# Vector engine's SiLU steps for the GLA output gate rescheduled over the attention slots, with the reciprocal done in two column halves

A Trainium2 kernel in raw Bass, reviewed for correctness before it was run.

## The reference

~~~python
import math
import jax, jax.numpy as jnp
from jax import lax
import numpy as np
D_MODEL = 1024
BATCH = 1
SEQ = 512
DEPTH = 1
D_FF = 2816
FOX_HEADS = 8
FOX_HEAD_DIM = 64
FOX_WIDTH = FOX_HEADS * FOX_HEAD_DIM
Q_BLOCK = 128
GLA_HEADS = 4
GLA_DK = 64
GLA_DV = 128
GLA_KEY_WIDTH = GLA_HEADS * GLA_DK
GLA_VAL_WIDTH = GLA_HEADS * GLA_DV
GLA_GATE_RANK = 16
GLA_TAU = 16.0
GLA_CHUNK = 64
NORM_EPS = 1e-6
IN_SPLITS = [FOX_WIDTH, FOX_WIDTH, FOX_WIDTH, FOX_HEADS,
             GLA_KEY_WIDTH, GLA_KEY_WIDTH, GLA_VAL_WIDTH, GLA_GATE_RANK, GLA_VAL_WIDTH,
             D_MODEL, D_MODEL]
D_IN = sum(IN_SPLITS)
IN_OFFSETS = [sum(IN_SPLITS[:i + 1]) for i in range(len(IN_SPLITS) - 1)]
kernel_name = "hybrid_fox_gla_gated_macaron"
def rmsnorm(x, g):
    xf = x.astype(jnp.float32)
    y = xf * lax.rsqrt(jnp.mean(xf * xf, axis=-1, keepdims=True) + NORM_EPS)
    return (y * g.astype(jnp.float32)).astype(x.dtype)
def swiglu(x, w_gate, w_up, w_down):
    return (jax.nn.silu(x @ w_gate) * (x @ w_up)) @ w_down
def forgetting_attention(q, k, v, log_f):
    B, S, H, Dh = q.shape
    c = jnp.cumsum(log_f, axis=1).transpose(0, 2, 1)
    scale = Dh ** -0.5
    qf, kf = q.astype(jnp.float32), k.astype(jnp.float32)
    outs = []
    for i in range(S // Q_BLOCK):
        q0 = i * Q_BLOCK
        kend = q0 + Q_BLOCK
        s = jnp.einsum('bqhd,bkhd->bhqk', qf[:, q0:kend], kf[:, :kend]) * scale
        bias = c[:, :, q0:kend, None] - c[:, :, None, :kend]
        mask = (q0 + jnp.arange(Q_BLOCK))[:, None] >= jnp.arange(kend)[None, :]
        s = jnp.where(mask, s + bias, -jnp.inf)
        p = jax.nn.softmax(s, axis=-1)
        outs.append(jnp.einsum('bhqk,bkhd->bqhd', p.astype(v.dtype), v[:, :kend]))
    return jnp.concatenate(outs, axis=1)
def gla_chunked(q, k, v, log_a):
    B, S, H, Dk = q.shape
    Dv = v.shape[-1]
    N, C = S // GLA_CHUNK, GLA_CHUNK
    def to_chunks(t):
        return t.astype(jnp.float32).reshape(B, N, C, H, t.shape[-1]).transpose(0, 3, 1, 2, 4)
    qc = to_chunks(q) * (Dk ** -0.5)
    kc, vc, gc = to_chunks(k), to_chunks(v), to_chunks(log_a)
    b = jnp.cumsum(gc, axis=3)
    b_last = b[:, :, :, -1:, :]
    q_in = qc * jnp.exp(b)
    k_in = kc * jnp.exp(-b)
    k_st = kc * jnp.exp(b_last - b)
    tril = jnp.tril(jnp.ones((C, C), dtype=bool))
    attn = jnp.where(tril, jnp.einsum('bhncd,bhnsd->bhncs', q_in, k_in), 0.0)
    o_intra = jnp.einsum('bhncs,bhnsv->bhncv', attn, vc)
    kv = jnp.einsum('bhnsd,bhnsv->bhndv', k_st, vc)
    decay = jnp.exp(b_last[:, :, :, 0, :])
    def step(state, inp):
        d, kvn = inp
        return d[..., None] * state + kvn, state
    s0 = jnp.zeros((B, H, Dk, Dv), jnp.float32)
    _, s_prev = lax.scan(step, s0, (jnp.moveaxis(decay, 2, 0), jnp.moveaxis(kv, 2, 0)))
    s_prev = jnp.moveaxis(s_prev, 0, 2)
    o = o_intra + jnp.einsum('bhncd,bhndv->bhncv', q_in, s_prev)
    return o.transpose(0, 2, 3, 1, 4).reshape(B, S, H, Dv).astype(v.dtype)
def hybrid_mixer(u, w_in, b_forget, w_alpha_up, b_alpha, gla_norm_g,
                 w_branch_fox, w_branch_gla, w_out):
    B, S, _ = u.shape
    z = u @ w_in
    (fq, fk, fv, f_logit, gq, gk, gv, a_lr, g_r, gate_fox, gate_gla) = jnp.split(z, IN_OFFSETS, axis=-1)
    log_f = jax.nn.log_sigmoid((f_logit + b_forget).astype(jnp.float32))
    o_fox = forgetting_attention(fq.reshape(B, S, FOX_HEADS, FOX_HEAD_DIM),
                                 fk.reshape(B, S, FOX_HEADS, FOX_HEAD_DIM),
                                 fv.reshape(B, S, FOX_HEADS, FOX_HEAD_DIM), log_f)
    o_fox = o_fox.reshape(B, S, FOX_WIDTH)
    log_a = jax.nn.log_sigmoid((a_lr @ w_alpha_up + b_alpha).astype(jnp.float32)) / GLA_TAU
    o_gla = gla_chunked(gq.reshape(B, S, GLA_HEADS, GLA_DK),
                        gk.reshape(B, S, GLA_HEADS, GLA_DK),
                        gv.reshape(B, S, GLA_HEADS, GLA_DV),
                        log_a.reshape(B, S, GLA_HEADS, GLA_DK))
    o_gla = rmsnorm(o_gla, gla_norm_g.reshape(GLA_HEADS, GLA_DV)).reshape(B, S, GLA_VAL_WIDTH)
    o_gla = o_gla * jax.nn.silu(g_r)
    y = jax.nn.sigmoid(gate_fox) * (o_fox @ w_branch_fox) + jax.nn.sigmoid(gate_gla) * (o_gla @ w_branch_gla)
    return y @ w_out
def setup_inputs(seed: int = 0) -> dict:
    key = jax.random.key(seed)
    ks = jax.random.split(key, 24)
    L = DEPTH
    def w(k, shape, fan_in):
        return jax.random.normal(k, shape, jnp.float32) * fan_in ** -0.5
    def gain(k, n):
        return 1.0 + 0.05 * jax.random.normal(k, (L, n), jnp.float32)
    return {
        "x": jax.random.normal(ks[0], (BATCH, SEQ, D_MODEL), jnp.float32),
        "ffn1_pre_g": gain(ks[1], D_MODEL),
        "ffn1_w_gate": w(ks[2], (L, D_MODEL, D_FF), D_MODEL),
        "ffn1_w_up": w(ks[3], (L, D_MODEL, D_FF), D_MODEL),
        "ffn1_w_down": w(ks[4], (L, D_FF, D_MODEL), D_FF),
        "ffn1_post_g": gain(ks[5], D_MODEL),
        "mix_pre_g": gain(ks[6], D_MODEL),
        "w_in": w(ks[7], (L, D_MODEL, D_IN), D_MODEL),
        "b_forget": 0.1 * jax.random.normal(ks[8], (L, FOX_HEADS), jnp.float32),
        "w_alpha_up": w(ks[9], (L, GLA_GATE_RANK, GLA_KEY_WIDTH), GLA_GATE_RANK),
        "b_alpha": 0.1 * jax.random.normal(ks[10], (L, GLA_KEY_WIDTH), jnp.float32),
        "gla_norm_g": gain(ks[11], GLA_VAL_WIDTH),
        "w_branch_fox": w(ks[12], (L, FOX_WIDTH, D_MODEL), FOX_WIDTH),
        "w_branch_gla": w(ks[13], (L, GLA_VAL_WIDTH, D_MODEL), GLA_VAL_WIDTH),
        "w_out": w(ks[14], (L, D_MODEL, D_MODEL), D_MODEL),
        "mix_post_g": gain(ks[15], D_MODEL),
        "ffn2_pre_g": gain(ks[16], D_MODEL),
        "ffn2_w_gate": w(ks[17], (L, D_MODEL, D_FF), D_MODEL),
        "ffn2_w_up": w(ks[18], (L, D_MODEL, D_FF), D_MODEL),
        "ffn2_w_down": w(ks[19], (L, D_FF, D_MODEL), D_FF),
        "ffn2_post_g": gain(ks[20], D_MODEL),
    }
def reference(x, ffn1_pre_g, ffn1_w_gate, ffn1_w_up, ffn1_w_down, ffn1_post_g,
              mix_pre_g, w_in, b_forget, w_alpha_up, b_alpha, gla_norm_g,
              w_branch_fox, w_branch_gla, w_out, mix_post_g,
              ffn2_pre_g, ffn2_w_gate, ffn2_w_up, ffn2_w_down, ffn2_post_g):
    h = x
    for l in range(DEPTH):
        f1 = swiglu(rmsnorm(h, ffn1_pre_g[l]), ffn1_w_gate[l], ffn1_w_up[l], ffn1_w_down[l])
        h = h + 0.5 * rmsnorm(f1, ffn1_post_g[l])
        m = hybrid_mixer(rmsnorm(h, mix_pre_g[l]), w_in[l], b_forget[l], w_alpha_up[l],
                         b_alpha[l], gla_norm_g[l], w_branch_fox[l], w_branch_gla[l], w_out[l])
        h = h + rmsnorm(m, mix_post_g[l])
        f2 = swiglu(rmsnorm(h, ffn2_pre_g[l]), ffn2_w_gate[l], ffn2_w_up[l], ffn2_w_down[l])
        h = h + 0.5 * rmsnorm(f2, ffn2_post_g[l])
    return h
_drawn_inputs = setup_inputs
def setup_inputs(seed=0):
    import zlib
    import numpy as np
    out = dict(_drawn_inputs(seed))
    spreads = {}
    factors = {'ffn2_post_g': 3.743}
    for name, (base, spread) in spreads.items():
        noise = np.random.default_rng([zlib.crc32(name.encode()), seed]).standard_normal(out[name].shape)
        drawn = base * np.exp(spread * noise) if base else spread * noise
        out[name] = __import__('jax').numpy.asarray(drawn.astype(out[name].dtype))
    for name, factor in factors.items():
        out[name] = (out[name] * factor).astype(out[name].dtype)
    return out
~~~

## The kernel before

This version passed the check below.

Parts that the change does not touch are left out, as marked.

~~~python
from contextlib import ExitStack
import concourse.bass as bass
from concourse import mybir
F32 = mybir.dt.float32
F32R = mybir.dt.float32r
ACT = mybir.ActivationFunctionType
ALU = mybir.AluOpType
AX = mybir.AxisListType
P = 128
N = 512
D = 1024
FF = 2816
KD, KF, TT = D // P, FF // P, N // P
HALF = D // 2
UNIT = 1024
SLOTS = 4
EPS = 1e-6
FOX_H, FOX_D = 8, 64
GLA_H, GLA_DK, GLA_DV, CHUNK = 4, 64, 128, 64
RANK, TAU = 16, 16.0
NCH = N // CHUNK
widths = [FOX_H * FOX_D] * 3 + [FOX_H, GLA_H * GLA_DK, GLA_H * GLA_DK, GLA_H * GLA_DV, RANK, GLA_H * GLA_DV, D, D]
(C_FQ, C_FK, C_FV, C_FL, C_GQ, C_GK, C_GV, C_AL, C_GR, C_GF, C_GG) = [sum(widths[:i]) for i in range(11)]
SMALL = 48
ALR = 32
FFN_UNITS = 2 * KF + KF
U_FFN1 = 0
U_MIX = U_FFN1 + FFN_UNITS
(U_SMALL, U_FK, U_FQ, U_FV, U_GV, U_GQ, U_GK, U_GR, U_GATE, U_OUT, U_FFN2) = [
    U_MIX + x for x in (0, 1, 5, 9, 13, 17, 19, 21, 25, 49, 57)]
INPUT = U_GQ - U_MIX
FV_BANKS, GV_BANKS = (1, 2, 3, 4), (0, 5, 6, 7)
B_S, B_PT, B_OT, B_FILL, B_GLA = (1, 2), (3, 7), 0, 4, (5, 6)
U_END = U_FFN2 + FFN_UNITS
CROWS = 96 + FOX_H
MASKED = -1e30
T_Q, T_K, T_V, T_GV, T_GQ, T_GK, T_KST = 0, 4, 8, 12, 16, 18, 20
T_OG = (T_GK, T_GQ, T_GK + 1, T_GQ + 1)
T_GR = (T_Q, T_Q + 1, T_K, T_K + 1)
# ... lines 40 to 44 left out
TILES = 2
PAIRS = 2
def macaron_layer(nc, x, g1pre, w1g, w1u, w1d, g1post, gmpre, w_in, b_forget, w_alpha, b_alpha,
                  gla_g, w_bf, w_bg, w_out, gmpost, g2pre, w2g, w2u, w2d, g2post, out):
    with ExitStack() as ctx:
        def sb(name, shape, dt=F32):
            return ctx.enter_context(nc.sbuf_tensor(name, shape, dt))
        def sem(name):
            return ctx.enter_context(nc.semaphore(name))
# ... lines 54 to 61 left out
        arena = sb("arena", [P, KF, N])
        og_hi = sb("og_hi", [P, GLA_H, N], F32R)
        og_lo = sb("og_lo", [P, GLA_H, N], F32R)
        of_hi, of_lo = a_hi, a_lo
        scr = sb("scr", [P, 7 * 1024])
# ... lines 67 to 78 left out
        small = scr[:, 6144:6656]
        gr_exp = small
        fsum = scr[:, 6656:7168]
        w_al = scr[:, 6656:6656 + 2 * P]
        msq = scr[:, 4096:6144].rearrange("p (h n) -> p h n", h=GLA_H)
        sig = scr[:, 0:2048].rearrange("p (b n) -> p b n", b=4)
        part = scr[:, 2048:4096].rearrange("p (b n) -> p b n", b=4)
# ... lines 86 to 97 left out
        bias_alpha = sb("bias_alpha", [P, 2])
        gn = sb("gn", [P, GLA_H])
        ms_post = sb("ms_post", [P, 12])
        ms_pre = sb("ms_pre", [P, 12])
# ... lines 102 to 109 left out
        bank = ctx.enter_context(nc.psum_tensor("bank", [P, 8, HALF], F32))
# ... lines 111 to 116 left out
        a_hi_ready, a_lo_ready = sem("a_hi_ready"), sem("a_lo_ready")
        silu_ready, hidden_ready = sem("silu_ready"), sem("hidden_ready")
        y_done, post_ms, post_ve, post_rstd = sem("y_done"), sem("post_ms"), sem("post_ve"), sem("post_rstd")
        y_scaled, h_new = sem("y_scaled"), sem("h_new")
        pre_ms, pre_ve, pre_rstd = sem("pre_ms"), sem("pre_ve"), sem("pre_rstd")
        normed_ready, uT_ready, uT_hi, uT_lo = sem("normed_ready"), sem("uT_ready"), sem("uT_hi"), sem("uT_lo")
        consts, const_step = sem("consts"), sem("const_step")
        evac = sem("evac")
        z_ready, z_out = sem("z_ready"), sem("z_out")
        f_act, f_dve, c_ready, bias_set = sem("f_act"), sem("f_dve"), sem("c_ready"), sem("bias_set")
        a_act, a_dve = sem("a_act"), sem("a_dve")
        scores_ready, max_ready, exp_done = sem("scores_ready"), sem("max_ready"), sem("exp_done")
        rinv_ready, probs_ready, pt_ready, pt_copied, pv_done = (
            sem("rinv_ready"), sem("probs_ready"), sem("pt_ready"), sem("pt_copied"), sem("pv_done"))
        fox_hi, fox_lo, fox_used = sem("fox_hi"), sem("fox_lo"), sem("fox_used")
        kst_ready, kst_copied = sem("kst_ready"), sem("kst_copied")
        attn_ready, attn_copied, attn_masked = sem("attn_ready"), sem("attn_copied"), sem("attn_masked")
        intra_zeroed = sem("intra_zeroed")
        kv_ready, state_ready = sem("kv_ready"), sem("state_ready")
        o_ready, sq_ready, gms_ready, gla_act, on_ready = (
            sem("o_ready"), sem("sq_ready"), sem("gms_ready"), sem("gla_act"), sem("on_ready"))
        ms_out, og_ready = sem("ms_out"), sem("og_ready")
        gr_e, gr_step, gr_ready = sem("gr_e"), sem("gr_step"), sem("gr_ready")
        og_raw, og_hi_ready = sem("og_raw"), sem("og_hi_ready")
        og_lo_ready, merged = sem("og_lo_ready"), sem("merged")
        gate_sig, gate_mul = sem("gate_sig"), sem("gate_mul")
        out_done = sem("out_done")
        steps = [(hh, qb) for hh in range(FOX_H) for qb in range(TT)]
        NS = len(steps)
        gla_steps = [("kst", 0), ("kst", 1)]
        for j in range(2):
            gla_steps += [("attn", 2 * j), ("attn", 2 * j + 1), ("kv", 2 * j), ("kv", 2 * j + 1),
                          ("o", 2 * j), ("ms", 2 * j), ("o", 2 * j + 1), ("ms", 2 * j + 1)]
        cum = scr[:, 2048:2560]
        def feature_bank(u):
            for first, banks in ((U_FK, (1, 2, 3, 4)), (U_FQ, (5, 6, 7, 0))):
                if first <= u < first + len(banks):
                    return banks[u - first]
        def y_tile(t):
            return bank[:, 2 * t:2 * t + 2, :]
        def uT_psum(t):
            return bank[:, 2 * t:2 * t + 2, :].rearrange("p b (k n) -> p (b k) n", k=KD // 2)
        def gain(g):
            return g.rearrange("(o n) -> o n", o=1).to_broadcast([P, D])
        gla_slots = {17: (0, 1), 18: (2, 3), 19: (4, 5), 22: (6,), 23: (7, 8), 24: (9, 10), 25: (11, 12),
                     26: (13,), 29: (14,), 30: (15, 16), 31: (17,)}
        gated_slots = {25: 0, 26: 1, 31: 2, 35: 3}
        SLOTS_B = NS + 4
        FILL = {}
        for f in range(8):
            k = 0
            for n, count in enumerate((3, 3, 2) if f < 7 else (1, 1, 1, 1, 2, 2)):
                FILL[4 * f + n] = (f, range(k, k + count))
                k += count
        FILLED = {4 * f + 3 if f < 7 else 34: f for f in range(8)}
        def gbank(g):
            return bank[:, B_GLA[g % 2], :]
        plain = {}
        for first, count, col in ((U_FK, 4, C_FK), (U_FQ, 4, C_FQ), (U_GQ, 2, C_GQ), (U_GK, 2, C_GK), (U_GR, 4, C_GR)):
            for m in range(count):
                plain[first + m] = col + m * P
        def kmajor(w, cols):
            return w[:, cols].rearrange("(k p) c -> p k c", p=P)
        block = ctx.enter_context(nc.Block())
        @block.sync
        def _(sp):
            def free(u, i=0):
                sp.wait_ge(lo_ready, i + (u - SLOTS + 1))
            def load(u, src, dst=None, i=0):
                free(u, i)
                dst = raw[:, slot(u), :] if dst is None else dst
                sp.dma_start(dst, src).then_inc(raw_in[slot(u)], 16)
            def tiles(u):
                return raw[:, slot(u), :].rearrange("p (k c) -> p k c", k=KD)
            def first_load(j):
                f = j // 2 * P
                sp.dma_start(tiles(j), kmajor((w1g, w1u)[j % 2], slice(f, f + P))).then_inc(raw_in[slot(j)], 16)
            def ffn_loads(u0, wg, wu, wd, peel):
                with sp.Fori(peel // 4, KF // 2) as i:
                    for j in range(4):
                        w = (wg, wu)[j % 2]
                        load(u0 + j, kmajor(w, bass.ds(i * 2 * P + (j // 2) * P, P)), tiles(u0 + j), i * 4)
                with sp.Fori(0, KF // 4) as i:
                    for j in range(4):
                        load(u0 + 2 * KF + j, wd[bass.ds(i * 4 * P + j * P, P), :], None, i * 4)
                for k in range(KF // 4 * 4, KF):
                    load(u0 + 2 * KF + k, wd[k * P:(k + 1) * P, :])
            for t in range(TT):
                sp.dma_start(h[:, t, :], x[t * P:(t + 1) * P, :]).then_inc(x_in[t], 16)
                if t:
                    first_load(t - 1)
            first_load(TT - 1)
            ffn_loads(U_FFN1, w1g, w1u, w1d, SLOTS)
            free(U_SMALL)
            st = raw[:, slot(U_SMALL), 0:KD * SMALL].rearrange("p (k c) -> p k c", k=KD)
            sp.dma_start(st[:, :, 0:FOX_H], kmajor(w_in, slice(C_FL, C_FL + FOX_H))).then_inc(raw_in[slot(U_SMALL)], 16)
            sp.dma_start(st[:, :, ALR:ALR + RANK], kmajor(w_in, slice(C_AL, C_AL + RANK))).then_inc(second_in[0], 16)
            for u in range(U_FK, U_GATE):
                if u == U_FK + 3:
                    sp.wait_ge(y_scaled, TT)
                    sp.dma_start(w_al[ALR:ALR + RANK, :], w_alpha).then_inc(w_al_in, 16)
                if u in plain:
                    load(u, kmajor(w_in, slice(plain[u], plain[u] + P)), tiles(u))
                else:
                    first, col = (U_FV, C_FV) if u < U_GV else (U_GV, C_GV)
                    k = 2 * (u - first)
                    load(u, w_in[k * P:(k + 2) * P, col:col + N].rearrange("(k p) c -> p k c", p=P),
                         raw[:, slot(u), :].rearrange("p (k c) -> p k c", k=2))
            with sp.Fori(0, KD // 4) as i:
                for m in range(4):
                    u = U_GATE + 3 * m
# ... lines 228 to 248 left out
        def _(act):
# ... lines 250 to 253 left out
            for dst, src in consts_dma:
                act.dma_start(dst, src, allow_slow_non_contiguous=True).then_inc(const_in, 16)
            def split(u, i=0, per=0, second=None):
                act.wait_ge(raw_in[slot(u)], i * (16 * per // SLOTS) + arrivals(u))
                if second is not None:
                    act.wait_ge(*second)
                if not isinstance(i, int) or u + per * i >= SLOTS:
# ... lines 261 to 288 left out
            def boundary(b, u_next, small_next=False):
# ... lines 290 to 298 left out
                uT_evac(q, 0)
                split(u_next, second=(second_in[0], 16) if small_next else None)
                uT_evac(q + 1, 1)
                post_sq(r + 3, 3, half)
# ... lines 303 to 347 left out
            for s in range(INPUT):
# ... lines 349 to 388 left out
                split(v + 4)
            for sl in range(SLOTS_B):
                if sl in FILLED:
                    f = FILLED[sl]
                    v = U_GQ + f
                    tile, scale = ((T_GQ + f, GLA_DK ** -0.5) if v < U_GK else (T_GK + v - U_GK, 1.0) if v < U_GR
                                   else (T_GR[v - U_GR], 1.0))
                    act.wait_ge(unit_used, v + 1)
                    if v >= U_GR:
# ... lines 398 to 408 left out
                if 2 <= sl < NS + 2:
# ... lines 410 to 414 left out
                    nc.scalar.activation(probsT[:, s % 2, 0:kend], bank[:, B_PT[s % 2], 0:kend],
                                         ACT.Copy).then_inc(pt_copied, 1)
                if sl >= 10 and (sl - 10) % 8 == 0:
                    p = (sl - 10) // 8
                    act.wait_ge(pv_done, 8 * p + 8)
                    nc.scalar.activation(of_hi[:, p, :], bank[:, B_OT, :], ACT.Copy).then_inc(fox_hi, 1)
                if sl == 9:
                    act.wait_ge(a_dve, 5)
                    nc.scalar.activation(ga, gb, ACT.Exp, scale=-1.0 / TAU).then_inc(a_act, 1)
                if sl in FILLED:
                    if v >= U_GR:
                        act.wait_ge(evac, 18 + f)
                        if v > U_GR:
                            act.wait_ge(gr_ready, v - U_GR)
                        nc.scalar.activation(gr_exp, arena[:, tile, :], ACT.Exp, scale=-1.0).then_inc(gr_e, 1)
                    split(v + 4, second=(second_in[0], 32) if v + 4 == U_GATE + 2 else None)
                for g in gla_slots.get(sl, ()):
                    kind, n = gla_steps[g]
                    if kind == "kst" and n == 1:
                        act.wait_ge(kst_ready, 2)
                        for i in range(2):
                            nc.scalar.activation(kst_tok[:, 2 * i:2 * i + 2, :].rearrange("p t f -> p (t f)"),
                                                 gbank(i), ACT.Copy).then_inc(kst_copied, 1)
                    if kind == "attn":
# ... lines 439 to 443 left out
                        for c in range(2):
                            rows = slice(c * CHUNK, (c + 1) * CHUNK)
                            nc.scalar.activation(intra[rows, n % 2, :, rows], src[rows, :, rows], ACT.Copy).then_inc(attn_copied, 1)
                    if kind == "o":
# ... lines 448 to 452 left out
                if sl == NS + 2:
                    act.wait_ge(ms_out, GLA_H)
                    nc.scalar.activation(msq, msq, ACT.Ln, bias=eps_t[:, :]).then_inc(gla_act, 1)
                    act.wait_ge(gla_act, 1)
                    nc.scalar.activation(msq, msq, ACT.Exp, scale=-0.5).then_inc(gla_act, 1)
            for n in range(GLA_H):
                act.wait_ge(og_ready, n + 1)
                nc.scalar.activation(og_hi[:, n, :], arena[:, T_OG[n], :], ACT.Copy).then_inc(og_hi_ready, 1)
            act.wait_ge(pv_done, NS)
            def four_tiles(i, last):
                for m in range(4):
                    for j in range(3):
                        v = U_GATE + 3 * m + j
                        if j < 2:
                            act.wait_ge(unit_used, i * 12 + (v + 1))
                            nc.scalar.activation(sig[:, 2 * (m % 2) + j, :], bank[:, 4 * ((m + 1) % 2) + j, :],
                                                 ACT.Sigmoid).then_inc(gate_sig, 1)
                        elif last and m == 3:
                            act.wait_ge(fox_used, KD)
                            for k in range(4):
# ... lines 473 to 475 left out
                        mm = k // 3
                        second = (second_in[mm % 2], i * 32 + 16 * (mm // 2 + 1 + (mm + 1) % 2)) if k % 3 == 2 else None
                        split(v + 4, i, 12, second)
            with act.Fori(0, KD // 4 - 1) as i:
# ... lines 480 to 486 left out
            ffn(U_FFN2, 1, A_FFN2)
            boundary(3, None)
        @block.vector
        def _(dve):
            V = nc.vector
# ... lines 492 to 499 left out
            def norm_in(q, t):
# ... lines 501 to 507 left out
                V.scalar_tensor_tensor(normed[:, q % 2, :], h[:, t, :], rstd_pre[:, q:q + 1], g_pre,
                                       ALU.mult, ALU.mult).then_inc(normed_ready, 1)
            def uT_rest(q, t):
                dve.wait_ge(uT_hi, q + 1)
                cols = slice(t * P, (t + 1) * P)
                V.tensor_tensor(u_lo[:, :, cols], uT_psum(t), u_hi[:, :, cols].bitcast(F32),
                                ALU.subtract).then_inc(uT_lo, 1)
            def with_gain(r, t):
# ... lines 516 to 518 left out
                if r >= 1:
                    dve.wait_ge(h_new, r)
                V.tensor_tensor(scaled, y_tile(t), g_post.rearrange("p (b n) -> p b n", b=2), ALU.mult).then_inc(y_scaled, 1)
            def add(r, t):
                dve.wait_ge(y_scaled, r + 1)
                dve.wait_ge(post_rstd, r + 1)
                V.scalar_tensor_tensor(h[:, t, :], scaled, rstd_post[:, r:r + 1], h[:, t, :],
                                       ALU.mult, ALU.add).then_inc(h_new, 1)
            def boundary(b, u_next):
                r, q = TT * (b - 1), TT * b
                if b == 3:
                    for t in range(TT):
                        with_gain(r + t, t)
                        add(r + t, t)
                    return
                for t in range(2):
                    with_gain(r + t, t)
                    add(r + t, t)
                    norm_in(q + t, t)
                uT_rest(q, 0)
                split(u_next)
                with_gain(r + 2, 2)
                uT_rest(q + 1, 1)
                add(r + 2, 2)
                with_gain(r + 3, 3)
                split(u_next + 1)
                norm_in(q + 2, 2)
                add(r + 3, 3)
                dve.wait_ge(lo_ready, u_next + 3)
                split(u_next + 3)
# ... lines 549 to 551 left out
            def ffn(u0, layer, a0):
                def pair(i, down):
                    for j in range(4):
                        if j % 2:
# ... lines 556 to 558 left out
                            V.tensor_tensor(arena[:, f, :], silu[:, j // 2, :].rearrange("p (o n) -> p o n", o=1),
                                            bank[:, j:j + 1, :], ALU.mult).then_inc(hidden_ready, 1)
                        split(u0 + j + 4, i, 4)
                        if down:
# ... lines 563 to 600 left out
            for s in range(INPUT):
                v = U_MIX + s
                if s == 1:
# ... lines 604 to 607 left out
                    V.tensor_tensor_scan(cum[0:FOX_H, :], ones[0:FOX_H, 0:1].to_broadcast([FOX_H, N]), fsum[0:FOX_H, :],
                                         0.0, ALU.mult, ALU.add).then_inc(f_dve, 1)
                    dve.wait_ge(f_dve, 2)
                    for r in (0, 64):
# ... lines 612 to 618 left out
                    dve.wait_ge(f_dve, 4)
                    V.tensor_scalar(c_neg[:, :], c_parts[:, :].bitcast(F32), -1.0, None, ALU.mult).then_inc(c_ready, 1)
                if s == 4:
                    dve.wait_ge(a_act, 3)
                    V.scalar_tensor_tensor(ga, ga, 0.0, gb, ALU.min, ALU.subtract).then_inc(a_dve, 1)
                    dve.wait_ge(a_dve, 1)
                    for j in range(2):
                        for n in range(NCH):
                            cols = slice(n * CHUNK, (n + 1) * CHUNK)
                            last = V.tensor_tensor_scan(gb[:, j, cols], ones[:, 0:1].to_broadcast([P, CHUNK]), ga[:, j, cols],
                                                        0.0, ALU.mult, ALU.add)
                    last.then_inc(a_dve, 1)
                if s == 5:
                    dve.wait_ge(a_dve, 2)
                    for j in range(2):
                        bj = gb[:, j, :].rearrange("p (n c) -> p n c", n=NCH)
                        last = V.tensor_tensor(arena[:, T_KST + j, :].rearrange("p (n c) -> p n c", n=NCH),
                                               bj[:, :, CHUNK - 1:CHUNK].to_broadcast([P, NCH, CHUNK]), bj, ALU.subtract)
                    last.then_inc(a_dve, 1)
                    dve.wait_ge(a_act, 4)
                    ends = ga.rearrange("p j (n c) -> p j n c", n=NCH)[:, :, :, CHUNK - 1]
                    V.tensor_copy(decay[:, :, :], ends).then_inc(a_dve, 1)
                split(v + 4)
            for sl in range(SLOTS_B):
                if sl < NS:
                    kend = (steps[sl][1] + 1) * P
                    dve.wait_ge(scores_ready, sl + 1)
                    V.tensor_reduce(neg_max[:, sl:sl + 1], bank[:, B_S[sl % 2], 0:kend], AX.X, ALU.max,
                                    negate=True).then_inc(max_ready, 1)
                if 1 <= sl <= NS:
                    s = sl - 1
                    dve.wait_ge(exp_done, s + 1)
                    V.reciprocal(rinv[:, s:s + 1], rowsum[:, s:s + 1]).then_inc(rinv_ready, 1)
                    dve.wait_ge(rinv_ready, s + 1)
                    V.tensor_scalar(probs[steps[s][1]], probs[steps[s][1]], rinv[:, s:s + 1], None,
                                    ALU.mult).then_inc(probs_ready, 1)
                for g in gla_slots.get(sl - 1, ()):
                    kind, n = gla_steps[g]
                    if kind == "kv" and n % 2:
                        j = n // 2
                        dve.wait_ge(kv_ready, n + 1)
                        if j:
                            dve.wait_ge(o_ready, 2)
                        for c in range(NCH - 1):
                            kv = gbank(g - 1 + c % 2)[:, (c // 2) * GLA_DV:(c // 2 + 1) * GLA_DV]
                            if c == 0:
                                V.tensor_copy(state[:, 1, :], kv).then_inc(state_ready, 1)
                            else:
                                dve.wait_ge(state_ready, j * (NCH - 1) + c)
                                V.scalar_tensor_tensor(state[:, c + 1, :], state[:, c, :], decay[:, j, c:c + 1],
                                                       kv, ALU.mult, ALU.add).then_inc(state_ready, 1)
                if sl >= 10 and (sl - 10) % 8 == 0:
                    p = (sl - 10) // 8
                    dve.wait_ge(fox_hi, p + 1)
                    V.tensor_tensor(of_lo[:, p, :], bank[:, B_OT, :], of_hi[:, p, :].bitcast(F32),
                                    ALU.subtract).then_inc(fox_lo, 1)
                if sl == 8:
                    dve.wait_ge(evac, 19)
                    qin = arena[:, T_GQ:T_GQ + 2, :]
                    V.tensor_tensor(qin, qin, ga, ALU.mult).then_inc(a_dve, 1)
                if sl == 16:
                    dve.wait_ge(evac, 21)
                    dve.wait_ge(a_act, 6)
                    kin, kst = arena[:, T_GK:T_GK + 2, :], arena[:, T_KST:T_KST + 2, :]
                    V.tensor_tensor(kst, kst, kin, ALU.mult).then_inc(a_dve, 1)
                    V.tensor_tensor(kin, kin, ga, ALU.mult).then_inc(a_dve, 1)
                if sl in FILLED:
                    split(U_GQ + FILLED[sl] + 4)
                if sl - 1 in FILLED and FILLED[sl - 1] >= 4:
                    n = FILLED[sl - 1] - 4
                    dve.wait_ge(gr_e, n + 1)
                    V.tensor_scalar(gr_exp, gr_exp, 1.0, None, ALU.add).then_inc(gr_step, 1)
                    dve.wait_ge(gr_step, 2 * n + 1)
                    V.reciprocal(gr_exp, gr_exp).then_inc(gr_step, 1)
                    dve.wait_ge(gr_step, 2 * n + 2)
                    gr = arena[:, T_GR[n], :]
                    V.tensor_tensor(gr, gr, gr_exp, ALU.mult).then_inc(gr_ready, 1)
                if sl in gated_slots:
                    n = gated_slots[sl]
                    dve.wait_ge(gr_ready, n + 1)
                    dve.wait_ge(on_ready, n + 1)
                    tile = arena[:, T_OG[n], :]
                    V.tensor_tensor(tile, tile, arena[:, T_GR[n], :], ALU.mult).then_inc(og_raw, 1)
                for g in gla_slots.get(sl, ()):
                    kind, n = gla_steps[g]
                    if kind == "o":
                        dve.wait_ge(sq_ready, n + 1)
                        V.tensor_scalar(arena[:, T_OG[n], :], gbank(g), gn[:, n:n + 1], None, ALU.mult).then_inc(on_ready, 1)
            for n in range(GLA_H + 1):
                if n < GLA_H:
                    tile = arena[:, T_OG[n], :]
                    dve.wait_ge(og_raw, n + 1)
                    dve.wait_ge(gla_act, 2)
                    V.tensor_tensor(tile, tile, msq[:, n, :], ALU.mult).then_inc(og_ready, 1)
                if n:
                    dve.wait_ge(og_hi_ready, n)
                    V.tensor_tensor(og_lo[:, n - 1, :], arena[:, T_OG[n - 1], :], og_hi[:, n - 1, :].bitcast(F32),
                                    ALU.subtract).then_inc(og_lo_ready, 1)
            def four_tiles(i, last):
                for m in range(4):
                    b0, s0 = 4 * ((m + 1) % 2), 2 * (m % 2)
                    v = U_GATE + 3 * m
                    split(v + 4, i, 12)
                    split(v + 5, i, 12)
                    if last and m == 3:
                        dve.wait_ge(fox_used, KD)
                        for k in range(4):
                            dve.wait_ge(merged, TILES + k + 1)
                            split_a(A_OUT + k, U_OUT + k, arena[:, k, :])
                    dve.wait_ge(gate_sig, i * 8 + (2 * m + 2))
                    dve.wait_ge(unit_used, i * 12 + (v + 3))
                    V.tensor_tensor(part[:, s0:s0 + 2, :], sig[:, s0:s0 + 2, :], bank[:, b0 + 2:b0 + 4, :],
                                    ALU.mult).then_inc(gate_mul, 1)
                    dve.wait_ge(gate_mul, i * 4 + (m + 1))
                    V.tensor_tensor(arena[:, bass.ds(i * 4 + m, 1), :], part[:, s0:s0 + 1, :], part[:, s0 + 1:s0 + 2, :],
                                    ALU.add).then_inc(merged, 1)
                    split(v + 6, i, 12)
            with dve.Fori(0, KD // 4 - 1) as i:
                four_tiles(i, False)
            four_tiles(KD // 4 - 1, True)
            dve.wait_ge(merged, TILES + KD)
            for k in range(4, KD):
                split(U_OUT + k)
                split_a(A_OUT + k, U_OUT + k, arena[:, k, :])
            boundary(2, U_FFN2)
            ffn(U_FFN2, 1, A_FFN2)
            boundary(3, None)
        @block.tensor
        def _(pe):
            mm = nc.tensor.matmul
            def weights(u, i=0, per=0):
                pe.wait_ge(lo_ready, i * per + (u + 1))
            def feature_product(u, dst, k_tiles=range(KD), rhs_hi=u_hi, rhs_lo=u_lo, k0=0, k1=KD - 1):
                for k in k_tiles:
                    w = slice(k * P, (k + 1) * P)
                    mm(dst, w_hi[:, slot(u), w], rhs_hi[:, k - k0, :], start=k == k0, stop=False)
                    mm(dst, w_hi[:, slot(u), w], rhs_lo[:, k - k0, :], start=False, stop=False)
                    last = mm(dst, w_lo[:, slot(u), w], rhs_hi[:, k - k0, :], start=False, stop=k == k1)
                return last
            def token_product(u, t, first, final):
                s, toks = slot(u), slice(t * P, (t + 1) * P)
                for a, w in ((a_hi, w_hi), (a_hi, w_lo), (a_lo, w_hi)):
                    for c in range(2):
                        last = mm(bank[:, 2 * t + c, :], a[:, s, toks], w[:, s, c * HALF:(c + 1) * HALF],
                                  start=first and a is a_hi and w is w_hi, stop=final and a is a_lo)
                return last
            def transposes(q, t):
# ... lines 766 to 770 left out
            def last_units(b, u0, a0):
                q = TT * b
                for t in range(TT):
                    for k in range(4):
# ... lines 775 to 778 left out
                        if t == TT - 1:
                            last.then_inc(unit_used, 1)
                            if k == 1 and b < 3:
                                transposes(q + 1, 1)
                    if t < TT - 1:
                        last.then_inc(y_done, 1)
                    if b < 3 and t == 2:
                        transposes(q, 0)
            def first_units(b, u0, small_first=False):
                q = TT * b
                def part(j, t0, t1, final=False):
                    toks, s = slice(t0 * P, t1 * P), slot(u0 + j)
                    m = SMALL if small_first and j == 0 else P
                    if t0 == 0:
                        weights(u0 + j)
                    dst = bank[0:m, j, toks]
                    for k in range(KD):
                        w = slice(k * m, (k + 1) * m)
                        mm(dst, w_hi[:, s, w], u_hi[:, k, toks], start=k == 0, stop=False)
                        mm(dst, w_hi[:, s, w], u_lo[:, k, toks], start=False, stop=False)
# ... lines 799 to 811 left out
            def ffn(u0, layer, a0, b):
# ... lines 813 to 820 left out
                def down(k, i=0, first=False):
                    weights(ud + k, i, 4)
                    pe.wait_ge(a_lo_ready, i * 4 + (a0 + k + 1))
                    for n, t in enumerate((0, 2, 3, 1)):
                        if first and t < 2:
                            pe.wait_ge(hidden_ready, PAIRS + layer * KF + KF - 1 + t)
                        last = token_product(ud + k, t, first, False)
# ... lines 828 to 847 left out
            for s in range(4, INPUT):
# ... lines 849 to 856 left out
                else:
                    first, banks = (U_FV, FV_BANKS) if v < U_GV else (U_GV, GV_BANKS)
                    for kk in range(2):
                        k = 2 * (v - first) + kk
                        w = slice(kk * HALF, (kk + 1) * HALF)
                        for t in range(TT):
                            toks = slice(t * P, (t + 1) * P)
                            dst = bank[:, banks[t], :]
                            mm(dst, u_hi[:, k, toks], w_hi[:, slot(v), w], start=k == 0, stop=False)
# ... lines 866 to 870 left out
            read = {"kst": lambda n: (kst_copied, n + 1), "attn": lambda n: (attn_copied, 2 * n + 2),
                    "kv": lambda n: (state_ready, (NCH - 1) * (n // 2 + 1)), "o": lambda n: (on_ready, n + 1),
                    "ms": lambda n: (ms_out, n + 1)}
            for sl in range(SLOTS_B):
                if sl < NS:
                    hh, qb = steps[sl]
                    kend, rows, toks = (qb + 1) * P, slice(64 * (hh % 2), 64 * (hh % 2) + 64), slice(qb * P, (qb + 1) * P)
                    dst = bank[:, B_S[sl % 2], 0:kend]
                    if sl >= 2:
                        pe.wait_ge(exp_done, sl - 1)
                    mm(dst, arena[rows, T_Q + hh // 2, toks], arena[rows, T_K + hh // 2, 0:kend], start=True, stop=False)
                    crows = slice(rows.start, rows.start + 32 + FOX_H)
                    sel_h = head_sel[crows, hh, 0:1]
                    mm(dst, c_parts[crows, toks], sel_h.to_broadcast([32 + FOX_H, kend]), start=False, stop=False)
                    mm(dst, sel_h.to_broadcast([32 + FOX_H, P]), c_neg[crows, 0:kend], start=False, stop=False)
                    mm(dst[:, qb * P:kend], ident_r[:, :], causal[:, :], start=False, stop=True).then_inc(scores_ready, 1)
                if sl in FILL:
# ... lines 888 to 892 left out
                    if k_tiles[-1] == KD - 1:
                        last.then_inc(unit_used, 1)
                for g in gla_slots.get(sl, ()):
                    kind, n = gla_steps[g]
                    if g == 0:
# ... lines 898 to 909 left out
                    if kind == "attn":
                        rows = slice(64 * (n % 2), 64 * (n % 2) + 64)
                        for t in range(TT):
                            toks = slice(t * P, (t + 1) * P)
                            last = mm(dst[:, toks], arena[rows, T_GK + n // 2, toks], arena[rows, T_GQ + n // 2, toks],
                                      start=True, stop=True)
                        last.then_inc(attn_ready, 1)
                    if kind == "kv":
                        j, part_n = n // 2, n % 2
                        pe.wait_ge(kst_copied, 2)
                        for c in range(part_n, NCH - 1, 2):
                            rows = slice(CHUNK * part_n, CHUNK * part_n + CHUNK)
                            for e in range(2):
                                hh = 2 * j + e
# ... lines 924 to 927 left out
                    if kind == "o":
                        pe.wait_ge(attn_masked, 2 * n + 2)
                        pe.wait_ge(state_ready, (NCH - 1) * (n // 2 + 1))
                        rows_k = slice(64 * (n % 2), 64 * (n % 2) + 64)
                        for t in range(TT):
                            mm(dst[:, t * P:(t + 1) * P], arena[:, T_GV + t, n * GLA_DV:(n + 1) * GLA_DV],
                               intra[:, n % 2, t, :], start=True, stop=False)
                            for c in (2 * t, 2 * t + 1):
                                if c:
                                    cols = slice(c * CHUNK, (c + 1) * CHUNK)
                                    last = mm(dst[:, cols], state[rows_k, c, :], arena[rows_k, T_GQ + n // 2, cols],
                                              start=False, stop=c % 2 == 1)
                        last.then_inc(o_ready, 1)
# ... lines 941 to 943 left out
                if 2 <= sl < NS + 2:
# ... lines 945 to 948 left out
                    for kb in range(steps[s][1] + 1):
                        cols = slice(kb * P, (kb + 1) * P)
                        last = nc.tensor.transpose(bank[:, B_PT[s % 2], cols], probs[steps[s][1]][:, cols], ident[:, :])
                    last.then_inc(pt_ready, 1)
                if 3 <= sl < NS + 3:
# ... lines 954 to 967 left out
            pe.wait_ge(pt_copied, NS)
            pe.wait_ge(on_ready, GLA_H)
            with pe.Fori(0, KD // 4) as i:
                for m in range(4):
# ... lines 972 to 980 left out
                    feature_product(v + 2, bank[:, b0 + 2, :], range(4), of_hi, of_lo, 0, 3).then_inc(fox_used, 1)
                    pe.wait_ge(og_lo_ready, GLA_H)
                    feature_product(v + 2, bank[:, b0 + 3, :], range(4, 8), og_hi, og_lo, 4, 7).then_inc(unit_used, 1)
            for k in range(4):
# ... lines 985 to 994 left out
        def _(pool):
            G = nc.gpsimd
# ... lines 997 to 1014 left out
            def rsqrt(arrived, n, ms, ve, rstd, stepped, ready, eps):
                pool.wait_ge(arrived, n + 1)
                c = slice(n, n + 1)
                G.tensor_scalar(ve[:, c], ms[:, c], eps, None, ALU.add).then_inc(stepped, 1)
                pool.wait_ge(stepped, n + 1)
                G.tensor_tensor(rstd[:, c], ve[:, c], half_neg[:, :], ALU.pow).then_inc(ready, 1)
# ... lines 1021 to 1042 left out
            G.memset(scr[:, 2048:3072], 0.0).then_inc(intra_zeroed, 1)
            for n in range(GLA_H):
                pool.wait_ge(attn_copied, 2 * n + 2)
                for c in range(2):
                    rows = slice(c * CHUNK, (c + 1) * CHUNK)
                    blk = intra[rows, n % 2, :, rows]
                    G.affine_select(out=blk, in_=blk, compare_op=ALU.is_ge, fill=0.0, base=0,
                                    pattern=[[0, TT], [1, CHUNK]], channel_multiplier=-1).then_inc(attn_masked, 1)
            pool.wait_ge(og_lo_ready, GLA_H)
            pool.wait_ge(pt_ready, NS)
            G.dma_start(g_pre, gain(g2pre)).then_inc(g_pre_in, 16)
# ... lines 1054 to 1059 left out
_INS = ["x", "ffn1_pre_g", "ffn1_w_gate", "ffn1_w_up", "ffn1_w_down", "ffn1_post_g", "mix_pre_g", "w_in",
        "b_forget", "w_alpha_up", "b_alpha", "gla_norm_g", "w_branch_fox", "w_branch_gla", "w_out",
        "mix_post_g", "ffn2_pre_g", "ffn2_w_gate", "ffn2_w_up", "ffn2_w_down", "ffn2_post_g"]
def kernel(**inputs):
# ... lines 1064 to 1068 left out
    for name in _INS:
        a = np.ascontiguousarray(inputs[name])[0]
        arrays[f"in_{name}"] = a
        args.append(nc.dram_tensor(f"in_{name}", a.shape, mybir.dt.from_np(a.dtype), kind="ExternalInput").ap())
    out = nc.dram_tensor("out", (N, D), F32, kind="ExternalOutput").ap()
# ... lines 1074 to 1077 left out
~~~

## The change

The change breaks up the Vector engine's work on the GLA output gate so that no single attention slot carries a whole 512-column reciprocal. A new table, `silu_slots`, gives the first three gate tiles two consecutive slots each. The first slot adds one and inverts columns 0 to 255; the second inverts columns 256 to 511 and multiplies the gate. The last tile keeps both pieces in the final slot, and the `gr_step` counts move from two to three increments per tile.

~~~diff
--- before.py
+++ after.py
@@ -168,8 +168,12 @@
             for n, count in enumerate((3, 3, 2) if f < 7 else (1, 1, 1, 1, 2, 2)):
                 FILL[4 * f + n] = (f, range(k, k + count))
                 k += count
         FILLED = {4 * f + 3 if f < 7 else 34: f for f in range(8)}
+        silu_slots = {SLOTS_B - 1: ((GLA_H - 1, 0), (GLA_H - 1, 1))}
+        for n in range(GLA_H - 1):
+            for piece in range(2):
+                silu_slots[4 * (n + 4) + 4 + piece] = ((n, piece),)
         def gbank(g):
             return bank[:, B_GLA[g % 2], :]
         plain = {}
         for first, count, col in ((U_FK, 4, C_FK), (U_FQ, 4, C_FQ), (U_GQ, 2, C_GQ), (U_GK, 2, C_GK), (U_GR, 4, C_GR)):
@@ -683,17 +687,19 @@
                     V.tensor_tensor(kst, kst, kin, ALU.mult).then_inc(a_dve, 1)
                     V.tensor_tensor(kin, kin, ga, ALU.mult).then_inc(a_dve, 1)
                 if sl in FILLED:
                     split(U_GQ + FILLED[sl] + 4)
-                if sl - 1 in FILLED and FILLED[sl - 1] >= 4:
-                    n = FILLED[sl - 1] - 4
-                    dve.wait_ge(gr_e, n + 1)
-                    V.tensor_scalar(gr_exp, gr_exp, 1.0, None, ALU.add).then_inc(gr_step, 1)
-                    dve.wait_ge(gr_step, 2 * n + 1)
-                    V.reciprocal(gr_exp, gr_exp).then_inc(gr_step, 1)
-                    dve.wait_ge(gr_step, 2 * n + 2)
-                    gr = arena[:, T_GR[n], :]
-                    V.tensor_tensor(gr, gr, gr_exp, ALU.mult).then_inc(gr_ready, 1)
+                for n, piece in silu_slots.get(sl, ()):
+                    if piece == 0:
+                        dve.wait_ge(gr_e, n + 1)
+                        V.tensor_scalar(gr_exp, gr_exp, 1.0, None, ALU.add).then_inc(gr_step, 1)
+                        dve.wait_ge(gr_step, 3 * n + 1)
+                    cols = slice(piece * N // 2, (piece + 1) * N // 2)
+                    V.reciprocal(gr_exp[:, cols], gr_exp[:, cols]).then_inc(gr_step, 1)
+                    if piece == 1:
+                        dve.wait_ge(gr_step, 3 * n + 3)
+                        gr = arena[:, T_GR[n], :]
+                        V.tensor_tensor(gr, gr, gr_exp, ALU.mult).then_inc(gr_ready, 1)
                 if sl in gated_slots:
                     n = gated_slots[sl]
                     dve.wait_ge(gr_ready, n + 1)
                     dve.wait_ge(on_ready, n + 1)
~~~

## The check

The check is the build for the chip, then a run in the instruction-level simulator with its race detector on. The run must end, and the outputs must be finite and agree with the reference within bounds. The ways it can end:

A. it passes
B. a data race: two accesses to the same memory (SBUF, PSUM or DRAM) that nothing orders, a PSUM bank conflict among them
C. a semaphore race: a wait that different increments can meet, or an increment or clear that is not ordered with a wait and can change what the wait sees
D. deadlock or hang: instructions wait on each other for ever, whether the build finds the cycle, the simulator stops, or the run times out
E. NaN or inf turns up in an output or on the way
F. wrong values: finite, but they differ from the reference by more than the check allows
G. a read of memory that was never written or still holds another tile's data, or an access out of bounds
H. the build refuses the kernel: no space, an operand or instruction that the hardware rules do not allow, or a check of the builder such as low-precision accumulation
I. the chip stops the program with an error

## The review, before the run

**Slot table.** `FILLED` maps 19, 23, 27 and 34 to f = 4 to 7, so the old code ran the gate in slots 20, 24, 28 and 35. The key `4 * (n + 4) + 4 + piece` gives 20/21, 24/25 and 28/29 for n = 0, 1, 2. `SLOTS_B - 1` is 35 for n = 3. No keys collide, and `range(SLOTS_B)` reaches 35, so all four tiles get both pieces in order.

**`gr_step`.** Each tile now makes three increments: the add, then two reciprocals. The waits are `3 * n + 1` after the add and `3 * n + 3` before the multiply. For n = 3 they are 10 and 12, and 12 is the total. Before tile n starts, the wait for 3n has already passed, so 3n+1 can only be met by its own add. All increments come from the Vector queue in program order. No other visible code waits on this semaphore; a stale count in an omitted line is the remaining doubt.

**Read after write in `gr_exp`.** Piece 1 issues no wait of its own before its reciprocal. It reads columns 256 to 511, written by the add one slot earlier (for tile 3, earlier in the same slot), and piece 0 on the same queue already waited for that add. Piece 0's reciprocal touches 0 to 255 only, so the halves do not overlap. The multiply reads all 512 columns after `3 * n + 3`, which covers both. The Trainium skill's Vector engine page says the drain does not make a same-engine dependent read safe; every such dependence here has a semaphore.

**Reuse of `gr_exp` by the Scalar engine.** It is one buffer, now held a slot longer for n = 0 to 2. The next Exp is guarded by `act.wait_ge(gr_ready, v - U_GR)`, and `gr_ready` is still raised only by the multiply. Exp n therefore starts after tile n-1 is fully consumed. The visible scr views beside it (`msq` at 4096:6144, `fsum` and `w_al` from 6656) do not overlap 6144:6656; `small` is the same range under its earlier use.

**The gate tile.** The Scalar engine's Exp waits for `evac` before reading `arena[:, tile, :]`. The Vector engine waits for `gr_e` in piece 0, and the in-place multiply comes later on the same queue. The Exp's read and the evacuation's write are both ordered before the multiply.

**Consumers.** `gated_slots` is {25: 0, 26: 1, 31: 2, 35: 3}. The multiplies fall in slots 21, 25, 29 and 35. The tightest are n = 1 (25, used in 26) and n = 3 (35, used in 35). In slot 35 the SiLU loop stands above the gated block, so `gr_ready >= 4` is raised before it is awaited. `on_ready` still comes from slots 22, 23, 29 and 30.

**Deadlock.** The place deserving the least trust is the later `gr_ready` against the Scalar engine's in-order queue.
- Slot 23 on Scalar waits for Vector slot 21, which needs score exponentials only through Scalar slot 20.
- Slot 27 waits for Vector slot 25, which needs exponentials through slot 24 and scores issued by PE slot 25. PE gets there after GLA steps 9 and 10, which need Vector slot 23 and Scalar slot 23 at the latest.
- Slot 34 waits for Vector slot 29.

Everything traced behind each of these Scalar waits lies in a slot earlier than that wait's own, so there is no cycle through it. The gate loop in Vector slot 25 stands before the GLA "o" work and waits on nothing from Scalar slot 27.

**Names, shapes, rules.** `cols` is 0:256 and 256:512 with N = 512. Rebinding `cols` and `n` harms nothing, because later uses in the loop assign their own values. The sliced reciprocal is fp32, SBUF to SBUF, in place with identical input and output patterns. No PSUM bank is touched.

**Numerics.** The elementwise arithmetic is the same: add one, reciprocal, multiply. Splitting by column changes no value, and every column is inverted exactly once.

Chances: A 0.95, B 0.015, C 0.01, D 0.01, E 0.002, F 0.005, G 0.003, H 0.004, I 0.001.

Forecast: A

## The result

The version passed the check.

## Which parts matter

Each of these was run through the same check:

- the change without its part at lines 687 to 695 (from `if sl - 1 in FILLED and FILLED[sl - 1] >= 4:`) of the kernel before: passed the check

## Why

The run decides the outcome: build, simulation and comparison all went through. The new schedule holds because each dependence through `gr_exp` keeps a semaphore, and the counts were rescaled with the number of instructions.

**The counts.** A tile now raises `gr_step` three times: the add and two reciprocals. The waits became `3 * n + 1` and `3 * n + 3`. Before tile n's add the value is at most 3n, so only that add can bring it to 3n + 1. Both reciprocals are needed to reach 3n + 3.

The easy slip was to keep the old `2 * n + 1` and `2 * n + 2`. Tile 0's multiply would then wait for 2, which the first half's reciprocal already meets, while the second half might still be in flight. For n = 1 the wait after the add would be for 3, already met by tile 0, so the reciprocal could read before the add had landed. Neither was run.

**The second half.** Piece 1 has no wait in front of its reciprocal. It needs none: in piece 0, one slot before or, for tile 3, earlier in the same slot, the same queue passed `dve.wait_ge(gr_step, 3 * n + 1)`, so the add over all 512 columns was complete. The two reciprocals touch columns 0:256 and 256:512, which do not overlap.

**The shared buffer.** `gr_exp` now stays live across two Vector slots for n = 0, 1 and 2. From the second gate tile on, the Scalar engine overwrites it only after `act.wait_ge(gr_ready, v - U_GR)`. `gr_ready` is still raised once per tile, by the multiply in piece 1. With it raised in piece 0, that wait alone would no longer keep the next Exp from columns not yet inverted or multiplied (not run).

**The consumer in the last slot.** `gated_slots` asks for tile 3 in slot 35, where both its pieces also run. In the Vector program the `silu_slots` loop stands first and `dve.wait_ge(gr_ready, n + 1)` follows, so the count is already on its way. With the two blocks in the opposite order, the Vector queue would stop at its wait for 4 before reaching the only instruction that raises it (not run). The other tiles finish in slots 21, 25 and 29 and are used in 25, 26 and 31.

**The later `gr_ready`.** It moved from Vector slots 20, 24 and 28 to 21, 25 and 29. The Scalar waits for 1, 2 and 3 stand in its slots 23, 27 and 34. Vector slot 25 needs `scores_ready` at 26 and `exp_done` at 25, so it needs exponentials up to step 24. Those come before the Scalar wait in slot 27, provided the Scalar engine issues step s in slot s; those lines are left out.

**Values.** The arithmetic is still add one, reciprocal, multiply, and every column is inverted exactly once.

The run without the new block keeps the old schedule and leaves `silu_slots` unused. Its pass shows that the table alone is harmless. It does not show which of the new waits are necessary. No run shows how far the multiply could be moved before the queues lock, or whether the new schedule is faster.

## On a chip

The pass does not show that the split saves time on a chip. The Trainium skill's page "VectorE: DVE Perf Modes" says each Vector instruction with an SBUF source pays a fixed extra latency, and the change adds one such instruction per gate tile; no timing was shown.

## The review in hindsight

The forecast was right. The deciding steps were the count, "Before tile n starts, the wait for 3n has already passed, so 3n+1 can only be met by its own add", and the order inside the last slot, "In slot 35 the SiLU loop stands above the gated block". Together they close the likeliest race and the likeliest hang with numbers.

The deadlock trace compared the slot that raises `gr_ready` with the slot that waits for it and found the producer earlier in each case. Part of that trace rests on lines not printed, such as where the Scalar engine issues the exponentials and who raises `ms_out`. The pass agrees with the trace but does not test those steps one by one. The review also said openly that an unseen use of `gr_step` could still matter; the pass gives no sign of one.

## What to carry to other kernels

When one instruction is split into pieces that raise the same semaphore, recompute every wait on it from the new number of increments per trip, and test the second trip, where an old threshold may already be met. Check that the buffer's release is raised only after the last piece. When the pieces move to later slots, compare the new producer slot with each consumer's slot, and where the two are equal on one queue, compare their order within it; across queues, also follow the waits that stand before each. The skill's Vector engine page says program order alone does not make a dependent read safe on that engine, so each piece needs a wait or an explicit drain that covers its producer, its own or an earlier one on the queue.
